# A change to a kernel

A Trainium2 kernel in raw Bass. Each change is traced through the code before it is run; then its result is given, and at the end why.

## The inputs

From the reference program:

~~~python
D_MODEL = 1024
BATCH = 1
SEQ = 256
DEPTH = 2
DEC_BATCH = 1
DEC_SEQ = 64
PAST_LEN = 256
CHUNK = 64
D_MIX = D_MODEL
CONV_DIM = D_MIX // 2
CONV_W = 3
GLA_HEADS = 4
GLA_DV = D_MIX - CONV_DIM
GLA_HEAD_V = GLA_DV // GLA_HEADS
GLA_HEAD_K = GLA_HEAD_V // 2
GLA_QK = GLA_HEADS * GLA_HEAD_K
GATE_RANK = 16
GATE_TEMP = 16.0
D_FF = 3584
N_EXPERTS = 8
TOP_K = 2
N_DENSE = (DEPTH + 1) // 2
N_MOE = DEPTH // 2
ALPHA = (2 * DEPTH) ** 0.25
BETA = (8 * DEPTH) ** -0.25
LN_EPS = 1e-5
IN_COLS = 3 * CONV_DIM + 2 * GLA_QK + 2 * GLA_DV + GATE_RANK
IN_SPLITS = (CONV_DIM, 2 * CONV_DIM, 3 * CONV_DIM, 3 * CONV_DIM + GLA_QK, 3 * CONV_DIM + 2 * GLA_QK,
             3 * CONV_DIM + 2 * GLA_QK + GLA_DV, 3 * CONV_DIM + 2 * GLA_QK + 2 * GLA_DV)
kernel_name = "hymba_conv_gla_deepnorm_stream_step"
_drawn_inputs = setup_inputs
def setup_inputs(seed: int = 0) -> dict:
    key = jax.random.key(seed)
    ks = jax.random.split(key, 24)
    f32 = jnp.float32
    def nrm(k, shape, scale):
        return jax.random.normal(k, shape, f32) * scale
    return {
        "x_prompt": nrm(ks[0], (BATCH, SEQ, D_MODEL), 1.0),
        "x_sample": nrm(ks[1], (DEC_BATCH, DEC_SEQ, D_MODEL), 1.0),
        "cache_conv": nrm(ks[2], (DEPTH, DEC_BATCH, CONV_W - 1, CONV_DIM), 1.0),
        "state_gla": nrm(ks[3], (DEPTH, DEC_BATCH, GLA_HEADS, GLA_HEAD_K, GLA_HEAD_V), 0.5),
        "ln_mix_g": 1.0 + nrm(ks[4], (DEPTH, D_MODEL), 0.02),
        "ln_mix_b": nrm(ks[5], (DEPTH, D_MODEL), 0.02),
        "w_in": nrm(ks[6], (DEPTH, D_MODEL, IN_COLS), D_MODEL ** -0.5),
        "w_alpha2": nrm(ks[7], (DEPTH, GATE_RANK, GLA_QK), GATE_RANK ** -0.5),
        "b_alpha": nrm(ks[8], (DEPTH, GLA_QK), 0.1),
        "conv_w": nrm(ks[9], (DEPTH, CONV_W, CONV_DIM), CONV_W ** -0.5),
        "gla_norm_g": 1.0 + nrm(ks[10], (DEPTH, GLA_HEAD_V), 0.02),
        "w_out": nrm(ks[11], (DEPTH, D_MIX, D_MODEL), BETA * D_MIX ** -0.5),
        "ln_ffn_g": 1.0 + nrm(ks[12], (DEPTH, D_MODEL), 0.02),
        "ln_ffn_b": nrm(ks[13], (DEPTH, D_MODEL), 0.02),
        "ffn_w_gate": nrm(ks[14], (N_DENSE, D_MODEL, D_FF), D_MODEL ** -0.5),
        "ffn_w_up": nrm(ks[15], (N_DENSE, D_MODEL, D_FF), D_MODEL ** -0.5),
        "ffn_w_down": nrm(ks[16], (N_DENSE, D_FF, D_MODEL), BETA * D_FF ** -0.5),
        "moe_router": nrm(ks[17], (N_MOE, D_MODEL, N_EXPERTS), D_MODEL ** -0.5),
        "moe_w_gate": nrm(ks[18], (N_MOE, N_EXPERTS, D_MODEL, D_FF), D_MODEL ** -0.5),
        "moe_w_up": nrm(ks[19], (N_MOE, N_EXPERTS, D_MODEL, D_FF), D_MODEL ** -0.5),
        "moe_w_down": nrm(ks[20], (N_MOE, N_EXPERTS, D_FF, D_MODEL), BETA * D_FF ** -0.5),
    }
def setup_inputs(seed=0):
    import zlib
    import numpy as np
    out = dict(_drawn_inputs(seed))
    spreads = {}
    factors = {'gla_norm_g': 6.596}
    for name, (base, spread) in spreads.items():
        noise = np.random.default_rng([zlib.crc32(name.encode()), seed]).standard_normal(out[name].shape)
        drawn = base * np.exp(spread * noise) if base else spread * noise
        out[name] = jnp.asarray(drawn.astype(out[name].dtype))
    for name, factor in factors.items():
        out[name] = (out[name] * factor).astype(out[name].dtype)
    return out
~~~

## The kernel

This version passes the check below. Parts that the changes do not touch are left out, as marked.

~~~python
from contextlib import ExitStack
import concourse.bass as bass
from concourse import mybir
F32 = mybir.dt.float32
F32R = mybir.dt.float32r
I32 = mybir.dt.int32
ALU = mybir.AluOpType
ACT = mybir.ActivationFunctionType
AXX = mybir.AxisListType.X
P = 128
UNIT = 2048
RAW = 6
SPLIT = 3
# ... lines 14 to 16 left out
def hybrid_stream_step(nc, x_prompt, x_sample, cache_conv, state_gla, ln_mix_g, ln_mix_b, w_in, w_alpha2,
# ... lines 18 to 20 left out
    DEPTH, D, IN_COLS = w_in.shape
    SEQ, DEC = x_prompt.shape[1], x_sample.shape[1]
    T = SEQ + DEC
    _, _, HEADS, DK, DV = state_gla.shape
    CONV_W, CONV = conv_w.shape[1:]
    RANK = w_alpha2.shape[1]
    F = ffn_w_gate.shape[2]
    E = moe_router.shape[2]
    ALPHA = (2 * DEPTH) ** 0.25
    GATE_TEMP = 16.0
    CHUNK = 64
    KT = D // P
    TT = -(-T // P)
# ... lines 34 to 38 left out
    CT = CONV // P
# ... lines 40 to 60 left out
    assert PER_CHUNK % RAW == 0 and PER_CHUNK % SPLIT == 0
    assert U_IN[1] == U_FFN + PER_CHUNK * FC
    MORE = 4
    BASE = E // 2 - 1
    STATIC = 2 * BASE
    SLOTS = STATIC + MORE + 2
# ... lines 67 to 79 stand in the diff
            if last and c == PC - 1:
                steps += [("down", c - 1, 0), ("T", c, 0), ("down", c - 1, 1)]
            elif c == PC - 1:
# ... lines 83 to 97 stand in the diff
            return ctx.enter_context(nc.sbuf_tensor(name, shape, dt))
        def sem(name):
            return ctx.enter_context(nc.semaphore(name))
        raw = sb("raw", [P, RAW * UNIT])
        whi = sb("whi", [P, SPLIT * UNIT], F32R)
        wlo = sb("wlo", [P, SPLIT * UNIT], F32R)
# ... lines 104 to 107 left out
        before = sb("before", [P, P])
# ... lines 109 to 121 left out
        u_mem = sb("u_mem", [P, CT * (T + 2 * (CONV_W - 1))])
# ... lines 123 to 153 left out
        v_tok = sbm("v_tok", [P, TT, HEADS * DV])
        kd_tok = sbm("kd_tok", [P, TT * HEADS * DK])
# ... lines 156 to 193 left out
        y_2 = sbx(rows_b, "y_2", [P, TT, D])
# ... lines 195 to 209 left out
        sbl("xg_rest", [P, KT * 4 * P - 2 * D])
        sg = sbl("sg", [P, 2, 512])
# ... lines 212 to 217 stand in the diff
        ident_r = sbl("ident_r", [P, P], F32R)
        ys = sbl("ys", [P, D])
# ... lines 220 to 255 left out
        sq_sums = sbl("sq_sums", [P, 2, TT])
        neg_mean = sbl("neg_mean", [P, TT])
        eps_1 = sbl("eps_1", [P, TT])
# ... lines 259 to 264 left out
        ps = [ctx.enter_context(nc.psum_tensor(f"ps{b}", [P, 512], F32)) for b in range(8)]
        raw_landed = [sem(f"raw_landed{r}") for r in range(RAW)]
        hi_ready, lo_ready, unit_used = sem("hi_ready"), sem("lo_ready"), sem("unit_used")
        prm_landed, small_landed, state_landed, half_landed = (sem(n) for n in (
            "prm_landed", "small_landed", "state_landed", "half_landed"))
        x_landed = [[sem(f"x_landed{h}_{t}") for t in range(TT)] for h in range(2)]
        const_step, const_ready = sem("const_step"), sem("const_ready")
        lr_split = sem("lr_split")
        prm_turned, prm_ready, x_turned = sem("prm_turned"), sem("prm_ready"), sem("x_turned")
        x_ready, xh_ready, xl_ready = sem("x_ready"), sem("xh_ready"), sem("xl_ready")
        tile_done = sem("tile_done")
        summed, sq_summed, squared, mean_done, msq_done, mean_sq, var_step, ln_var, rstd_ready, centered, scaled = (
            sem(n) for n in ("summed", "sq_summed", "squared", "mean_done", "msq_done", "mean_sq", "var_step", "ln_var",
                             "rstd_ready", "centered", "scaled"))
        by_layer = lambda name: [sem(f"{name}{l}") for l in range(DEPTH)]
# ... lines 280 to 287 stand in the diff
            by_layer(n) for n in ("cv_step", "y_conv", "yh_ready", "yl_ready", "r_ready"))
        col_hi, col_lo, nmr_ready, x_unit, x_norm = (sem(n) for n in ("col_hi", "col_lo", "nmr_ready", "x_unit", "x_norm"))
        tile_scaled, tile_shifted = sem("tile_scaled"), sem("tile_shifted")
        d_silu, d_hid, d_hh, d_hl, d_added = (sem(n) for n in ("d_silu", "d_hid", "d_hh", "d_hl", "d_added"))
        mean_copied, turned_in = sem("mean_copied"), sem("turned_in")
        lg_turned, cleared = sem("lg_turned"), sem("cleared")
        lg_done, xt_done, xth_ready, xtl_ready, rt_step, rt_exp, pos_done, ctl_ready = (sem(n) for n in (
            "lg_done", "xt_done", "xth_ready", "xtl_ready", "rt_step", "rt_exp", "pos_done",
            "ctl_ready"))
# ... lines 297 to 302 stand in the diff
            "y_parked", "last_parked", "rows_known", "acc_ready", "combined", "acc_hi_ready",
            "acc_lo_ready"))
        x_cleared, x_filled, slots_known, x_sent, x_back = (sem(n) for n in (
            "x_cleared", "x_filled", "slots_known", "x_sent", "x_back"))
        y_fetched = [[sem(f"y_fetched{m}_{t}") for t in range(TT)] for m in range(2)]
        gT_hi_ready = sem("gT_hi_ready")
        r_tok, sum_ready, mean_tok, mean_ready, sq_tok, ln_tok, rs_ready, z_ready = (sem(n) for n in (
            "r_tok", "sum_ready", "mean_tok", "mean_ready", "sq_tok", "ln_tok", "rs_ready", "z_ready"))
        y_ready, y_stored, stored = sem("y_ready"), sem("y_stored"), sem("stored")
# ... lines 312 to 315 left out
        def part(t, n, ring, h):
            return flat(t, n, ring)[:, UNIT // 2 * h:UNIT // 2 * h + UNIT // 2]
        def upto(n, i, per):
            return n if i is None else i * per + n
# ... lines 320 to 325 left out
        BUSY = {"x lands": 5, "x tile": 2, "first unit": 1, "norm": 4, "router norm": 15, "logits": 3, "first gather": 5}
        RT_LOGITS, RT_SEL, RT_DIFF = 2, 11, 23
        XT_ORDER = [0, 2, 4, 1, 3, 5]
# ... lines 329 to 334 stand in the diff
        EARLY = 2
        neg_mean_x = kd_tok[:, 0:T]
# ... lines 337 to 357 left out
        def _(sp):
            def load(n, src, a, i=None, per=0):
                if n >= RAW:
                    sp.wait_ge(lo_ready, upto(2 * (n - RAW + 1), i, 2 * per))
                sp.dma_start(slot(raw, n, RAW, a), src).then_inc(raw_landed[n % RAW], 16)
# ... lines 363 to 428 left out
            pairs = sp.value_load(ctl[0:1, N_AT:N_AT + 1], min_val=BASE, max_val=BASE + MORE // 2)
# ... lines 430 to 443 left out
        def _(pool):
# ... lines 445 to 478 left out
            pool.memset(v_tok[CHUNK:P, TT - 1, :], 0.0).then_inc(const_ready, 1)
# ... lines 480 to 487 left out
            for l in range(DEPTH):
# ... lines 489 to 496 left out
                if l == 0:
# ... lines 498 to 503 left out
                    pool.dma_start(y_park[fill:SLOTS * P, :], ffn_w_down[0, 0:SLOTS * P - fill, :]
                                   ).then_inc(y_parked, 16)
                    add_bias(1, o_ffn_b, 1.0)
            pool.wait_ge(unit_used, 2 * (U_OUT[1] + UNITS_OUT))
            for n, rows_of in enumerate((xt_hi[TOK[2]:P, 2, :].bitcast(F32), xt_lo[TOK[2]:P, 2, :].bitcast(F32),
                                         acc[TOK[2]:P, 2, :], gT_hi[:, T:TT * P].bitcast(F32),
                                         gT_lo[:, T:TT * P].bitcast(F32))):
# ... lines 511 to 516 stand in the diff
            def park(i, a, parked):
                pool.wait_ge(ys_ready, upto(2 * a + 3, i, 4))
                row = 2 * P * i + P * a if isinstance(i, int) else pool.snap(i * (2 * P) + a * P)
                pool.dma_start(y_park[bass.ds(row, P), :], ys[:]).then_inc(parked, 16)
# ... lines 521 to 531 left out
            def load_rows(i):
                for a in range(2):
                    row = 2 * P * i + P * a if isinstance(i, int) else pool.snap(i * (2 * P) + a * P)
                    pool.dma_start(x_rows[:, a, :], x_park[bass.ds(row, P), :]).then_inc(x_back, 16)
            def fetch(m, y):
                for t in range(TT):
                    n = TOK[t]
                    pool.indirect_dma_start(out=y[0:n, t, :], out_offset=None, in_=y_park[:, :],
                                            in_offset=bass.IndirectOffsetOnAxis(ap=row_i[0:n, m, t:t + 1], axis=0)
                                            ).then_inc(y_fetched[m][t], 16)
            park(0, 0, y_parked)
            send_rows()
# ... lines 544 to 561 stand in the diff
            def split_product(out, pairs, start, stop):
                for j, (wh, wl, hi, lo) in enumerate(pairs):
                    pe.matmul(out, wh, hi, start=start and j == 0, stop=False)
                    pe.matmul(out, wh, lo, start=False, stop=False)
                    mm = pe.matmul(out, wl, hi, start=False, stop=stop and j == len(pairs) - 1)
                return mm
            def two_tiles(n, wait_input, order=range(KT), hi=None, lo=None, wide=T, between={}):
                for j, k in enumerate(order):
# ... lines 570 to 572 left out
                    for half in range(2):
                        cols = slice(P * half, P * half + P)
                        pair = (slot(whi, n, SPLIT, KT)[:, k, cols], slot(wlo, n, SPLIT, KT)[:, k, cols],
# ... lines 576 to 640 left out
            def mixer(l):
# ... lines 642 to 648 left out
                def turn_kv():
                    pe.wait_ge(gate_dve[l], GD_KD)
                    for t in range(TT):
                        for h in range(PAIRS):
                            at = (t % 2) * 256 + P * h
# ... lines 654 to 672 stand in the diff
                            mm = pe.matmul(ps[4 + par][:, P * n:P * n + P], kg[r, pair, P * t:P * t + P],
                                           proj[r, TQ + pair, P * t:P * t + P], start=True, stop=True)
                            if n == 2 * PAIRS - 1:
                                mm.then_inc(score_done[l], 1)
# ... lines 677 to 686 left out
                def states():
                    pe.wait_ge(score_read[l], 2)
                    for n in range(PAIRS):
                        for par in range(2):
                            r = slice(DK * par, DK * par + DK)
                            mm = pe.matmul(ps[4 + par][0:DEC, CHUNK * n:CHUNK * n + CHUNK], kg[r, n, 2 * P:T],
# ... lines 693 to 699 stand in the diff
                                mm = head_state(2 * t + par, h, ps[6 + par], t * 256)
                                if t == LAST // 2 - 1 and h == HEADS - 1:
                                    mm.then_inc(ds_done[l], 1)
                    pe.wait_ge(score_read[l], 3)
                    chunk_state(LAST, ps[4], 0).then_inc(ds_done[l], 1)
                def outputs():
                    pe.wait_ge(st_step[l], ST_STEPS)
                    pe.wait_ge(score_read[l], 4)
# ... lines 708 to 776 left out
            def dense_mixer():
                def chunk(c, first=False, last=False):
# ... lines 779 to 811 left out
                    for m in range(4):
                        pairs = [(slot(whi, n, SPLIT, 4)[:, k, P * m:P * m + P],
# ... lines 814 to 828 left out
            def router():
# ... lines 830 to 853 left out
                for g in range(GATHERS):
# ... lines 855 to 857 left out
                    if g >= 2:
                        pe.wait_ge(job_read, g - 1)
                    gather(g, ps[6 + g % 2])
            def gather(g, bank):
                for kk in range(2):
                    k = 2 * g + kk
                    for n, xt in enumerate((xt_hi, xt_lo)):
                        for t in range(TT):
                            mm = pe.matmul(bank[:, 2 * P * kk:2 * P * kk + 2 * P], xt[:, t, P * k:P * k + P],
                                           pick[:, t, :, :].rearrange("p a s -> p (a s)"),
# ... lines 868 to 883 stand in the diff
                        for j in range(4):
                            k = 4 * half + j
                            if j % 2 == 0:
                                pe.wait_ge(lo_ready, upto(2 * n + j // 2 + 1, i, 2 * PER_PAIR))
                            wh, wl = slot(whi, n, SPLIT, 4)[:, j, :], slot(wlo, n, SPLIT, 4)[:, j, :]
# ... lines 889 to 894 left out
                    elif part == "down" and steps is FINAL and c == PC - 1:
                        if half == 0:
# ... lines 897 to 909 stand in the diff
                            k = 2 * half + j
                            pe.wait_ge(lo_ready, upto(2 * n + j + 1, i, 2 * PER_PAIR))
                            for hT, ws in ((hT_hi, (whi, wlo)), (hT_lo, (whi,))):
                                for w in ws:
                                    for d in range(2):
                                        mm = pe.matmul(ps[4 + d][:], hT[:, c % 2, k, :],
                                                       slot(w, n, SPLIT, 2)[:, j, 512 * d:512 * d + 512],
                                                       start=fc == 0 and k == 0 and hT is hT_hi and w is whi,
                                                       stop=fc == FC - 1 and k == 3 and hT is hT_lo)
# ... lines 919 to 925 stand in the diff
                            pe.wait_ge(m_hid, upto(c + 2, i, PC))
                            for f in range(4):
                                mm = pe.transpose(bank[:, P * f:P * f + P], hm[:, c % 2, P * f:P * f + P], ident[:])
                            mm.then_inc(job_done, 1)
                        elif part == "GT":
# ... lines 931 to 934 left out
                            mm.then_inc(job_done, 1)
                        else:
# ... lines 937 to 942 left out
                            mm.then_inc(job_done, 1)
# ... lines 944 to 950 left out
            def last_down(i, n):
                pe.wait_ge(lo_ready, upto(2 * (n + 2), i, 2 * PER_PAIR))
# ... lines 953 to 980 left out
            turned = {}
            mixer(0)
# ... lines 983 to 989 stand in the diff
            with pe.Fori(2, pairs) as i:
                pair(i, PAIR)
            pair(pairs, FINAL)
            combine()
        @block.scalar
        def _(act):
            def round_unit(n, i=None, per=0):
                act.wait_ge(raw_landed[n % RAW], upto(16 * (n // RAW + 1), i, 16 * (per // RAW)))
                if n < U_MOE:
                    if n >= SPLIT:
                        act.wait_ge(unit_used, upto(2 * (n - SPLIT + 1), i, 2 * per))
                    act.activation(flat(whi, n, SPLIT), flat(raw, n, RAW), ACT.Copy).then_inc(hi_ready, 2)
                    return
                for h in range(2):
                    act.wait_ge(unit_used, upto(2 * (n - SPLIT) + h + 1, i, 2 * per))
                    act.activation(part(whi, n, SPLIT, h), part(raw, n, RAW, h), ACT.Copy).then_inc(hi_ready, 1)
            def round_half(n, h):
                act.wait_ge(raw_landed[n % RAW], 16 * (n // RAW + 1))
                act.wait_ge(unit_used, 2 * (n - SPLIT + 1))
                act.activation(part(whi, n, SPLIT, h), part(raw, n, RAW, h), ACT.Copy).then_inc(hi_ready, 1)
# ... lines 1010 to 1012 left out
            for h, landed in enumerate((half_landed, raw_landed[0])):
                for k in range(KT // 2 * h, KT // 2 * h + KT // 2):
                    act.wait_ge(x_turned, k + 1)
                    act.activation(xh[:, k, 0:T], ps[X_BANK[k]][:, 0:T], ACT.Copy).then_inc(xh_ready, 1)
                act.wait_ge(landed, 16)
                act.activation(part(whi, 0, SPLIT, h), part(raw, 0, RAW, h), ACT.Copy).then_inc(hi_ready, 1)
            round_unit(1)
            act.wait_ge(small_landed, 16 * SMALL_LOADS)
            act.activation(w_parts[:, :, :, 0:RANK], w_lr, ACT.Copy).then_inc(lr_split, 1)
# ... lines 1022 to 1065 left out
            def mixer(l):
                def low_rank():
                    if l == 0:
                        act.wait_ge(prm_turned, 1)
                        act.activation(prm[:], ps[5][:, 0:N_PRM], ACT.Copy).then_inc(prm_ready, 1)
                    act.wait_ge(lr_done, l + 1)
                    act.activation(lrT[:], ps[4][0:LRC, 0:T], ACT.Copy).then_inc(lr_ready, 1)
# ... lines 1073 to 1090 left out
                    act.activation(gc, gc, ACT.Exp, scale=1.0 / GATE_TEMP).then_inc(gate_act[l], 1)
                def read_v():
# ... lines 1093 to 1103 stand in the diff
                def squares():
                    act.preload_act_table_set(LOG_EXP)
# ... lines 1106 to 1118 left out
                def round_y(order):
                    def run():
                        for k in order:
# ... lines 1122 to 1125 left out
                            act.activation(y_hi(k), og_tile(k), ACT.Copy).then_inc(yh_ready[l], 1)
# ... lines 1127 to 1130 left out
                if l == 0:
                    hooks[4] = [lambda: act.activation(xh[:, :, T:W], columns(), ACT.Copy).then_inc(col_hi, 1)]
# ... lines 1133 to 1172 left out
            def dense_mixer():
                def chunk(c, first=False, last=False):
                    for j in range(PER_CHUNK):
# ... lines 1176 to 1183 left out
                        for half in range(2):
# ... lines 1185 to 1191 left out
                            else:
                                act.wait_ge(d_hid, upto(2 * q + half + 1, c, 4))
                                act.activation(hh[:, 2 * q + half, :], hid[:, half, 0:T], ACT.Copy).then_inc(d_hh, 1)
# ... lines 1195 to 1205 left out
            def router():
# ... lines 1207 to 1217 left out
                for g in range(GATHERS):
                    act.wait_ge(job_done, g + 1)
# ... lines 1220 to 1227 left out
                act.activation(ident_r[:], ident[:], ACT.Copy).then_inc(ys_ready, 1)
            def hi_of_pair(g, bank):
                act.activation(xg[:, 2 * g:2 * g + 2, 0, :], bank[:].rearrange("p (k s) -> p k s", k=2), ACT.Copy
# ... lines 1231 to 1238 stand in the diff
                        if second and part == "up" and half and c in (2, 4, 6):
                            act.wait_ge(x_sent, 16 * 2 * TT)
                            act.activation(acc[:, c // 2 - 1, :], acc[:, c // 2 - 1, :], ACT.Copy, scale=ALPHA
                                           ).then_inc(acc_ready, 1)
                        if not (first and unit == 1) and (not last or unit + AHEAD <= PER_PAIR):
                            round_unit(n + AHEAD, i, PER_PAIR)
                        if part == "gate" and half:
                            act.wait_ge(unit_used, upto(2 * (n + 1), i, 2 * PER_PAIR))
                            act.wait_ge(m_hid, upto(max(0, c - 1) + 1, i, PC))
                            act.activation(sg[:, c % 2, :], ps[2 * (c % 2)][:], ACT.Silu).then_inc(m_silu, 1)
                        if last and part == "up" and half and c >= PC - TT:
                            t = c - (PC - TT)
                            act.wait_ge(combined, TT + t + 1)
                            act.activation(acc_hi[:, t, :], acc[:, t, :], ACT.Copy).then_inc(acc_hi_ready, 1)
                        if last and part == "down" and c == PC - 1 and half == 0:
                            act.preload_act_table_set(LOG_EXP)
                        if part == "down" and half and c % FC == FC - 1:
                            a = c // FC
                            if last and a:
                                for d in range(2):
                                    act.wait_ge(ys_done, d + 1)
                                    act.activation(ys_hi[:, 512 * d:512 * d + 512], ps[4 + d][:], ACT.Copy,
                                                   accum_out=ys_sums[:, d:d + 1]).then_inc(ys_hi_ready, 1)
                                continue
                            act.wait_ge(unit_used, upto(2 * (n + 1), i, 2 * PER_PAIR))
                            act.wait_ge(y_parked, upto(16 * a + 16, i, 32))
                            for d in range(2):
                                act.activation(ys[:, 512 * d:512 * d + 512], ps[4 + d][:], ACT.Copy
                                               ).then_inc(ys_ready, 1)
# ... lines 1268 to 1274 stand in the diff
                    elif part == "GT":
                        act.activation(gT_hi[:, 0:T], bank[:, 0:T], ACT.Copy).then_inc(gT_hi_ready, 1)
                    else:
                        hi_of_pair(c, bank)
            def final_norm():
                for d in range(2):
                    for t in range(TT):
# ... lines 1282 to 1285 left out
                        act.activation(hm[0:n, (TT * d + t) % 2, :], ps[OUT_BANKS[t][d]][0:n, :], ACT.Square,
                                       accum_out=sq_sums[0:n, d, t:t + 1]).then_inc(sq_tok, 1)
                for t in range(TT):
                    n = TOK[t]
                    act.wait_ge(sum_ready, 2 + t + 1)
                    act.activation(rs_tok[0:n, t:t + 1], eps_1[0:n, t:t + 1], ACT.Ln, bias=cst[0:n, 0:1],
# ... lines 1292 to 1294 left out
                                   ).then_inc(rs_ready, 1)
            mixer(0)
# ... lines 1297 to 1303 stand in the diff
            with act.Fori(2, pairs) as i:
                pair(i, PAIR)
            pair(pairs, FINAL)
            final_norm()
        @block.vector
        def _(dve):
            def rest_unit(n, i=None, per=0):
                if n < U_MOE:
                    dve.wait_ge(hi_ready, upto(2 * (n + 1), i, 2 * per))
                    dve.tensor_tensor(flat(wlo, n, SPLIT), flat(raw, n, RAW), flat(whi, n, SPLIT).bitcast(F32),
                                      ALU.subtract).then_inc(lo_ready, 2)
                    return
                for h in range(2):
                    dve.wait_ge(hi_ready, upto(2 * n + h + 1, i, 2 * per))
                    dve.tensor_tensor(part(wlo, n, SPLIT, h), part(raw, n, RAW, h), part(whi, n, SPLIT, h).bitcast(F32),
                                      ALU.subtract).then_inc(lo_ready, 1)
            def rest_halves(n):
                for h in range(2):
                    dve.wait_ge(hi_ready, 2 * n + h + 1)
                    dve.tensor_tensor(part(wlo, n, SPLIT, h), part(raw, n, RAW, h), part(whi, n, SPLIT, h).bitcast(F32),
                                      ALU.subtract).then_inc(lo_ready, 1)
# ... lines 1325 to 1334 left out
            def rest_of_first(h):
                dve.wait_ge(hi_ready, h + 1)
                dve.tensor_tensor(part(wlo, 0, SPLIT, h), part(raw, 0, RAW, h), part(whi, 0, SPLIT, h).bitcast(F32),
                                  ALU.subtract).then_inc(lo_ready, 1)
# ... lines 1339 to 1414 left out
            def mixer(l):
# ... lines 1416 to 1419 left out
                def log_gates():
                    dve.wait_ge(gate_act[l], 4)
                    dve.scalar_tensor_tensor(out=ga[:], in0=ga[:], scalar=0.0, in1=gc, op0=ALU.min,
                                             op1=ALU.subtract).then_inc(gate_dve[l], 1)
# ... lines 1424 to 1427 left out
                def gated_qk():
# ... lines 1429 to 1436 left out
                    dve.tensor_tensor(gc.rearrange("p h (c t) -> p h c t", t=CHUNK),
                                      b[:, :, :, CHUNK - 1:CHUNK].to_broadcast([P, PAIRS, NCH, CHUNK]), b,
                                      ALU.subtract).then_inc(gate_dve[l], 1)
                def kd():
                    dve.wait_ge(gate_act[l], 7)
# ... lines 1442 to 1451 stand in the diff
                        for t in range(2):
                            mm = dve.copy_predicated(
                                score[:, t, par::2, :], causal[:].unsqueeze(1).to_broadcast([P, 2, P]),
                                ps[4 + par][:, 256 * t:256 * t + 256].rearrange("p (h i) -> p h i", h=2))
                        mm.then_inc(score_read[l], 1)
                def state_chain():
                    for par in range(2):
                        dve.wait_ge(score_done[l], 3 + par)
# ... lines 1460 to 1463 left out
                        ).then_inc(score_read[l], 1)
# ... lines 1465 to 1470 left out
                    for c in range(1, LAST):
                        dve.wait_ge(st_step[l], done)
                        for h in range(PAIRS):
                            at = (c // 2) * 256 + DV * h
                            last = CHUNK * c + CHUNK - 1
# ... lines 1476 to 1611 left out
            def dense_mixer():
# ... lines 1613 to 1629 left out
                def chunk(c, first=False, last=False):
                    for j in range(PER_CHUNK):
# ... lines 1632 to 1648 left out
                        else:
                            for m in range(4):
                                if m == 3 or j == 4 and not last:
                                    dve.wait_ge(unit_used, upto(2 * (n + 1), c, 2 * PER_CHUNK))
                                else:
                                    dve.wait_ge(tile_done, upto(TD_FFN + 4 + m + 1 + (3 if last and j == 5 else 0), c, TD_CHUNK))
# ... lines 1655 to 1677 left out
            def router():
                n = 0
                def xt_rest(first, end):
                    for m in range(first, end):
# ... lines 1682 to 1685 left out
                        dve.tensor_tensor(xt_lo[0:TOK[t], t, cols], ps[XT_BANK[j]][0:TOK[t], :],
                                          xt_hi[0:TOK[t], t, cols].bitcast(F32), ALU.subtract).then_inc(xtl_ready, 1)
# ... lines 1688 to 1690 left out
                def step(ins):
                    nonlocal n
                    n += 1
                    ins.then_inc(rt_step, 1)
# ... lines 1695 to 1701 stand in the diff
                step(dve.tensor_copy(lgT, ps[0][0:E, 0:T]))
                assert n == RT_LOGITS
                dve.wait_ge(lg_turned, 1)
# ... lines 1705 to 1802 left out
            def rows_of_tokens(c, step):
# ... lines 1804 to 1844 left out
                elif c == 4:
                    for t in range(TT):
                        ins = dve.tensor_scalar(pick_g[:, t, :], slot_no[:], qpos[:, t, E - 1:E], comb[:, t, E - 1:E],
                                                ALU.is_equal, ALU.mult)
                    ins.then_inc(rows_known, 1)
            def combine(m, y, t):
                n = TOK[t]
                dve.wait_ge(acc_ready, 3 * TT)
                dve.wait_ge(y_fetched[m][t], 16)
                if m:
                    dve.wait_ge(combined, t + 1)
                dve.scalar_tensor_tensor(out=acc[0:n, t, :], in0=y[0:n, t, :], scalar=gate_at[0:n, m, t:t + 1],
                                         in1=acc[0:n, t, :], op0=ALU.mult, op1=ALU.add,
# ... lines 1858 to 1865 stand in the diff
                        if not (first and unit == 1) and (not last or unit + AHEAD <= PER_PAIR):
                            rest_unit(n + AHEAD, i, PER_PAIR)
                        if part == "up" and half:
                            dve.wait_ge(unit_used, upto(2 * (n + 1), i, 2 * PER_PAIR))
                            dve.wait_ge(m_silu, upto(c + 1, i, PC))
                            dve.tensor_tensor(hm[:, c % 2, :], sg[:, c % 2, :], ps[2 * (c % 2) + 1][:], ALU.mult
                                              ).then_inc(m_hid, 1)
                            if first:
                                tables(c, step)
                                rows_of_tokens(c - 8, step)
                            if last:
                                if 3 <= c < 3 + TT:
                                    combine(0, y_1, c - 3)
                                elif 9 <= c < 9 + TT:
                                    combine(1, y_2, c - 9)
                            if last and c >= PC - TT:
                                t = c - (PC - TT)
                                dve.wait_ge(acc_hi_ready, t + 1)
                                dve.tensor_tensor(acc_lo[:, t, :], acc[:, t, :], acc_hi[:, t, :].bitcast(F32), ALU.subtract
                                                  ).then_inc(acc_lo_ready, 1)
                        continue
                    bank = ps[6 + job % 2]
                    job += 1
                    if part == "T":
                        turns += 1
                        dve.wait_ge(hT_hi_ready, upto(turns, i, PC))
                        dve.tensor_tensor(hT_lo[:, c % 2, :, :].rearrange("p f s -> p (f s)"), bank[:],
                                          hT_hi[:, c % 2, :, :].rearrange("p f s -> p (f s)").bitcast(F32), ALU.subtract
                                          ).then_inc(job_read, 1)
                    elif part == "GT":
                        dve.wait_ge(gT_hi_ready, 1)
                        dve.tensor_tensor(gT_lo[:, 0:T], bank[:, 0:T], gT_hi[:, 0:T].bitcast(F32), ALU.subtract
                                          ).then_inc(job_read, 1)
                    else:
                        dve.wait_ge(xg_hi_ready, upto(GATHERS + c + 1, i, GATHERS))
                        lo_of_pair(c, bank)
            def final_norm():
# ... lines 1903 to 1923 left out
                def less_mean():
# ... lines 1925 to 1928 left out
                    dve.tensor_tensor(eps_1[:], eps_1[:], sq_sums[:, 0, :], ALU.add).then_inc(mean_ready, 1)
# ... lines 1930 to 1958 left out
                    finished(2, cols, 1)
            mixer(0)
# ... lines 1961 to 1967 stand in the diff
            with dve.Fori(2, pairs) as i:
                pair(i, PAIR, step)
            pair(pairs, FINAL, step)
# ... lines 1971 to 1974 left out
def kernel(**inputs):
# ... lines 1976 to 1980 left out
    for name in _INS:
        a = np.ascontiguousarray(inputs[name])
        arrays[f"in_{name}"] = a
        args.append(nc.dram_tensor(f"in_{name}", a.shape, mybir.dt.from_np(a.dtype), kind="ExternalInput").ap())
# ... lines 1985 to 1989 left out
    for i, shape in enumerate(shapes):
        args.append(nc.dram_tensor(f"out_{i}", shape, F32, kind="ExternalOutput").ap())
# ... lines 1992 to 1994 left out
~~~

## The check

Each version is built for the chip and then run in the instruction-level simulator with its race detector on. The run must end, and the outputs must be finite and agree with the reference within bounds. A version can fail by a data race, a semaphore race, a deadlock, NaN or inf, wrong values, a read of memory that it has not written, or a refusal by the build. The simulator fills memory that was never written with NaN and refuses most reads of bytes that still belong to an earlier tile. The race detector takes semaphore waits and drains, with what follows from them, as order. Queue order serves between TensorE's matmuls and transposes, except in the row-tile case below; on another engine it does not order a compute instruction's write after an earlier compute instruction's read, whatever the distance. It also counts as data races, when nothing orders them, two engines on one PSUM bank and 32-partition quadrant, reads included; two matmuls from different row tiles of one tiling mode into one bank and quadrant; and two Pool instructions in which different Q7 cores both read or both write the same 16 partitions, the cores being counted from each operand's start partition. A wait on an engine's compute instruction covers its earlier compute instructions. Most reads of SBUF or PSUM bytes last written under another tensor's name are refused, padding included.

## Change 1, to the kernel above

~~~diff
--- before.py
+++ after.py
@@ -67,13 +67,16 @@
     ROOM = SLOTS - STATIC
     SRC = 2 * E + 2
     PC = 2 * FC
-    def pair_steps(last):
+    TURNED = range(1, PC - 1)
+    def pair_steps(first=False, last=False):
         steps = []
         for c in range(PC):
             steps.append(("gate", c, 0))
-            if c:
+            if c == 1 or c and first:
                 steps.append(("T", c - 1, 0))
             steps.append(("gate", c, 1))
+            if c > 1 and not first:
+                steps.append(("R", c - 1, 0))
             if last and c == 6:
                 steps.append(("GT", 0, 0))
             steps += [("up", c, 0), ("up", c, 1)]
@@ -83,15 +86,22 @@
                 steps += [("X", 0, 0), ("X", 1, 0), ("down", c - 1, 0), ("T", c, 0), ("X", 2, 0),
                           ("down", c - 1, 1), ("X", 3, 0)]
             elif c:
-                steps += [("down", c - 1, 0), ("down", c - 1, 1)]
+                steps.append(("down", c - 1, 0))
+                if not first:
+                    steps.append(("Z", c, 0))
+                steps.append(("down", c - 1, 1))
         return steps + [("down", PC - 1, 0), ("down", PC - 1, 1)]
-    PAIR, FINAL = pair_steps(False), pair_steps(True)
-    UNITS = [s for s in PAIR if s[0] in ("gate", "up", "down")]
-    assert UNITS == [s for s in FINAL if s[0] in ("gate", "up", "down")]
+    def units_of(steps):
+        return [s for s in steps if s[0] in ("gate", "up", "down")]
+    def jobs_of(steps):
+        return sum(s[0] in ("T", "X", "GT") for s in steps)
+    FIRST, PAIR, FINAL = pair_steps(first=True), pair_steps(), pair_steps(last=True)
+    UNITS = units_of(PAIR)
+    assert UNITS == units_of(FINAL) == units_of(FIRST)
     PER_PAIR = len(UNITS)
-    PER_JOBS = len(PAIR) - PER_PAIR
-    LAST_JOBS = len(FINAL) - PER_PAIR
-    assert PER_PAIR % RAW == 0 and PER_PAIR % SPLIT == 0 and PER_JOBS % 2 == 0
+    PER_JOBS = jobs_of(PAIR)
+    PER_TURNS = len(TURNED)
+    assert PER_PAIR % RAW == 0 and PER_PAIR % SPLIT == 0 and PER_JOBS % 2 == 0 and jobs_of(FIRST) % 2 == 0
     ctx = ExitStack()
     with ctx:
         def sb(name, shape, dt=F32):
@@ -212,6 +222,8 @@
         hm = sbl("hm", [P, 2, 512])
         hT_hi = sbl("hT_hi", [P, 2, 4, P], F32R)
         hT_lo = sbl("hT_lo", [P, 2, 4, P], F32R)
+        hz = u_mem[:, 0:4 * P]
+        hT = u_mem[:, 4 * P:8 * P].rearrange("p (f s) -> p f s", f=4)
         pick = sbl("pick", [P, TT, 2, P], F32R)
         gT_hi = sbl("gT_hi", [P, TT * P], F32R)
         gT_lo = sbl("gT_lo", [P, TT * P], F32R)
@@ -280,8 +292,8 @@
         lr_done, lr_ready, z_done, o_read, ms_done, silu_done, rows_ready, rows_turned, rowsT_ready = (sem(n) for n in (
             "lr_done", "lr_ready", "z_done", "o_read", "ms_done", "silu_done", "rows_ready", "rows_turned", "rowsT_ready"))
         proj_ready, gate_act, gate_dve = (by_layer(n) for n in ("proj_ready", "gate_act", "gate_dve"))
-        kd_turned, v_turned, kd_read, v_read, score_done, score_read = (by_layer(n) for n in (
-            "kd_turned", "v_turned", "kd_read", "v_read", "score_done", "score_read"))
+        kd_turned, v_turned, kd_read, v_read = (sem(n) for n in ("kd_turned", "v_turned", "kd_read", "v_read"))
+        score_done, score_read = (by_layer(n) for n in ("score_done", "score_read"))
         ds_done, st_step, o_done, o_sq, ms_act, og_step = (by_layer(n) for n in (
             "ds_done", "st_step", "o_done", "o_sq", "ms_act", "og_step"))
         cv_step, y_conv, yh_ready, yl_ready, r_ready = (
@@ -297,6 +309,7 @@
         pick_ready, xg_hi_ready, gb_landed = sem("pick_ready"), sem("xg_hi_ready"), sem("gb_landed")
         job_done, job_read, m_silu, m_hid, hT_hi_ready = (sem(n) for n in (
             "job_done", "job_read", "m_silu", "m_hid", "hT_hi_ready"))
+        hz_ready, hT_copied, hT_lo_ready = sem("hz_ready"), sem("hT_copied"), sem("hT_lo_ready")
         ys_ready, ys_done, ys_hi_ready, ys_lo_ready = (sem(n) for n in (
             "ys_ready", "ys_done", "ys_hi_ready", "ys_lo_ready"))
         y_parked, last_parked, rows_known, acc_ready, combined, acc_hi_ready, acc_lo_ready = (sem(n) for n in (
@@ -329,6 +342,7 @@
         XT_BANK = {0: 6, 2: 7, 4: 3, 1: 4, 3: 5, 5: 2}
         SMALL_LOADS = 4
         GATHERS = KT // 2
+        FIRST_JOB = GATHERS + jobs_of(FIRST) - PER_JOBS
         OUT_BANKS = [(0, 1), (2, 3), (6, 7)]
         N_AT = 4
         Y_ORDER = [4, 5, 6, 7, 0, 1, 2, 3]
@@ -511,6 +525,7 @@
                 if n:
                     pool.wait_ge(cleared, n)
                 pool.memset(rows_of, 0.0).then_inc(cleared, 1)
+            pool.memset(neg_mean[:], 0.0).then_inc(hT_copied, PER_TURNS)
             pool.wait_ge(y_parked, 16)
             pool.wait_ge(ctl_ready, 1)
             pairs = pool.value_load(ctl[0:1, N_AT:N_AT + 1], min_val=BASE, max_val=BASE + MORE // 2)
@@ -544,18 +559,41 @@
             load_rows(1)
             park(0, 1, y_parked)
             pool.wait_ge(y_parked, 48)
-            with pool.Fori(1, pairs) as i:
-                park(i, 0, y_parked)
-                load_rows(pool.snap(i + 1))
+            def turn_blocks(c, i):
+                pool.wait_ge(hz_ready, upto(c, i, PER_TURNS))
+                pool.wait_ge(hT_lo_ready, upto(c - 1, i, PER_TURNS))
+                pool.nop(nofuse=True)
+                z = hz.rearrange("p (f j s) -> p f j s", f=4, j=4)
+                for j in range(4):
+                    for q in range(4):
+                        ins = pool.tensor_copy(hT[32 * j:32 * j + 32, :, 32 * q:32 * q + 32], z[32 * q:32 * q + 32, :, j, :])
+                ins.then_inc(hT_copied, 1)
+            def pair(i):
+                for c in TURNED:
+                    turn_blocks(c, i)
+                    if c == 7:
+                        park(i, 0, y_parked)
+                    if c == 8:
+                        load_rows(i + 1 if isinstance(i, int) else pool.snap(i + 1))
                 park(i, 1, y_parked)
                 pool.wait_ge(y_parked, upto(48, i, 32))
+            pair(1)
+            with pool.Fori(2, pairs) as i:
+                pair(i)
             pool.wait_ge(rows_known, 1)
             fetch(0, y_1)
-            park(pairs, 0, last_parked)
-            pool.wait_ge(last_parked, 16)
-            fetch(1, y_2)
             for t in range(TT):
-                pool.wait_ge(y_fetched[1][t], 16)
+                pool.wait_ge(y_fetched[0][t], 16)
+            for c in TURNED:
+                turn_blocks(c, pairs)
+                if c == 7:
+                    park(pairs, 0, last_parked)
+                    pool.wait_ge(hT_copied, upto(c + 1, pairs, PER_TURNS))
+                    pool.nop(nofuse=True)
+                    pool.wait_ge(last_parked, 16)
+                    fetch(1, y_2)
+                    for t in range(TT):
+                        pool.wait_ge(y_fetched[1][t], 16)
             pool.wait_ge(stored, 16 * LAYER_STORES * DEPTH)
         @block.tensor
         def _(pe):
@@ -654,19 +692,19 @@
                             mm = pe.transpose(ps[4 + t // 2][0:TOK[t], at:at + P],
                                               proj[:, TK + h, P * t:P * t + TOK[t]], ident[:])
                         if t >= TT - 2:
-                            mm.then_inc(kd_turned[l], 1)
+                            mm.then_inc(kd_turned, 1)
                     pe.wait_ge(proj_ready[l], TV + VT)
                     for t in range(2):
                         for h in range(VT):
                             mm = pe.transpose(ps[6 + t][:, P * h:P * h + P], proj[:, TV + h, P * t:P * t + P],
                                               ident[:])
-                        mm.then_inc(v_turned[l], 1)
+                        mm.then_inc(v_turned, 1)
                 def scores():
-                    pe.wait_ge(v_read[l], 1)
+                    pe.wait_ge(v_read, 3 * l + 1)
                     for h in range(VT):
                         mm = pe.transpose(ps[6][0:DEC, P * h:P * h + P], proj[:, TV + h, 2 * P:T], ident[:])
-                    mm.then_inc(v_turned[l], 1)
-                    pe.wait_ge(kd_read[l], 2)
+                    mm.then_inc(v_turned, 1)
+                    pe.wait_ge(kd_read, 2 * l + 2)
                     for n, (t, pair) in enumerate((t, pair) for t in range(2) for pair in range(PAIRS)):
                         for par in range(2):
                             r = slice(DK * par, DK * par + DK)
@@ -693,7 +731,7 @@
                                            proj[r, TQ + n, 2 * P:T], start=True, stop=True)
                             if n == PAIRS - 1:
                                 mm.then_inc(score_done[l], 1)
-                    pe.wait_ge(v_read[l], 3)
+                    pe.wait_ge(v_read, 3 * l + 3)
                     for t in range(LAST // 2):
                         for h in range(HEADS):
                             for par in range(2):
@@ -868,16 +906,18 @@
                                            start=n == 0 and t == 0, stop=n == 1 and t == TT - 1)
                 mm.then_inc(job_done, 1)
             def pair(i, steps, first=False):
-                unit, job = 0, GATHERS
+                unit, job, per_jobs = 0, *((GATHERS, jobs_of(FIRST)) if first else (FIRST_JOB, PER_JOBS))
                 for part, c, half in steps:
                     a, fc = c // FC, c % FC
+                    if part in ("Z", "R"):
+                        continue
                     if first and (part, c, half) == ("gate", 1, 0):
                         pe.wait_ge(acc_ready, 2 * TT)
                     if part in ("gate", "up"):
                         n = U_MOE + unit
                         unit += 1
                         if part == "gate" and c == 0:
-                            pe.wait_ge(job_read, upto(GATHERS if half else GATHERS - 2, i, PER_JOBS))
+                            pe.wait_ge(job_read, upto(job if half else job - 2, i, per_jobs))
                         if half == 0 and part == "gate":
                             pe.wait_ge(m_hid, upto(max(0, c - 1) + 1, i, PC))
                         bank = ps[2 * (c % 2) + (part == "up")]
@@ -897,13 +937,16 @@
                             pe.wait_ge(m_hid, upto(PC + 1, i, PC))
                             kept(0)
                             kept(1)
-                            pe.wait_ge(job_read, upto(turned[c], i, PER_JOBS))
+                            pe.wait_ge(job_read, upto(turned[c], i, per_jobs))
                             last_down(i, U_MOE + unit)
                     elif part == "down":
                         n = U_MOE + unit
                         unit += 1
                         if half == 0:
-                            pe.wait_ge(job_read, upto(turned[c], i, PER_JOBS))
+                            if first or c not in TURNED:
+                                pe.wait_ge(job_read, upto(turned[c], i, per_jobs))
+                            else:
+                                pe.wait_ge(hT_lo_ready, upto(c, i, PER_TURNS))
                             if fc == 0:
                                 pe.wait_ge(ys_ready, upto(2 * a + 1, i, 4))
                         for j in range(2):
@@ -919,7 +962,7 @@
                             mm.then_inc(unit_used, 1)
                     else:
                         bank = ps[6 + job % 2]
-                        pe.wait_ge(job_read, upto(job - 1, i, PER_JOBS))
+                        pe.wait_ge(job_read, upto(job - 1, i, per_jobs))
                         job += 1
                         if part == "T":
                             turned[c] = job
@@ -983,7 +1026,7 @@
             dense_mixer()
             mixer(1)
             router()
-            pair(0, PAIR, first=True)
+            pair(0, FIRST, first=True)
             pe.wait_ge(ctl_ready, 1)
             pairs = pe.value_load(ctl[0:1, N_AT:N_AT + 1], min_val=BASE, max_val=BASE + MORE // 2)
             pair(1, PAIR)
@@ -1093,11 +1136,11 @@
                     if l:
                         act.wait_ge(x_filled, 16 * SLOTS)
                     for t in range(2):
-                        act.wait_ge(v_turned[l], t + 1)
-                        act.activation(v_tok[:, t, :], ps[6 + t][:], ACT.Copy).then_inc(v_read[l], 1)
+                        act.wait_ge(v_turned, 3 * l + t + 1)
+                        act.activation(v_tok[:, t, :], ps[6 + t][:], ACT.Copy).then_inc(v_read, 1)
                 def read_v_sample():
-                    act.wait_ge(v_turned[l], 3)
-                    act.activation(v_tok[0:DEC, TT - 1, :], ps[6][0:DEC, :], ACT.Copy).then_inc(v_read[l], 1)
+                    act.wait_ge(v_turned, 3 * l + 3)
+                    act.activation(v_tok[0:DEC, TT - 1, :], ps[6][0:DEC, :], ACT.Copy).then_inc(v_read, 1)
                 def silu():
                     act.wait_ge(proj_ready[l], TG + VT)
                     act.activation(proj[:, TG:TG + VT, :], proj[:, TG:TG + VT, :], ACT.Silu).then_inc(silu_done, 1)
@@ -1231,8 +1274,14 @@
                                ).then_inc(xg_hi_ready, 1)
             def pair(i, steps, first=False, second=False):
                 last = steps is FINAL
-                unit, job = 0, GATHERS
+                unit, job, per_jobs = 0, *((GATHERS, jobs_of(FIRST)) if first else (FIRST_JOB, PER_JOBS))
                 for part, c, half in steps:
+                    if part == "Z":
+                        continue
+                    if part == "R":
+                        act.wait_ge(hT_copied, upto(c, i, PER_TURNS))
+                        act.activation(hT_hi[:, c % 2, :, :], hT, ACT.Copy).then_inc(hT_hi_ready, 1)
+                        continue
                     if part in ("gate", "up", "down"):
                         n = U_MOE + unit
                         unit += 1
@@ -1268,7 +1317,7 @@
                         continue
                     bank = ps[6 + job % 2]
                     job += 1
-                    act.wait_ge(job_done, upto(job, i, PER_JOBS))
+                    act.wait_ge(job_done, upto(job, i, per_jobs))
                     if part == "T":
                         act.activation(hT_hi[:, c % 2, :, :].rearrange("p f s -> p (f s)"), bank[:], ACT.Copy
                                        ).then_inc(hT_hi_ready, 1)
@@ -1297,7 +1346,7 @@
             dense_mixer()
             mixer(1)
             router()
-            pair(0, PAIR, first=True)
+            pair(0, FIRST, first=True)
             act.wait_ge(ctl_ready, 1)
             pairs = act.value_load(ctl[0:1, N_AT:N_AT + 1], min_val=BASE, max_val=BASE + MORE // 2)
             pair(1, PAIR, second=True)
@@ -1442,10 +1491,10 @@
                     k = proj[:, TK:TK + PAIRS, :]
                     dve.tensor_tensor(k, k, gc, ALU.mult).then_inc(gate_dve[l], 1)
                 def read_kd():
-                    dve.wait_ge(kd_turned[l], 1)
-                    dve.tensor_copy(kd_tok[:, 0:512], ps[4][:]).then_inc(kd_read[l], 1)
-                    dve.wait_ge(kd_turned[l], 2)
-                    dve.tensor_copy(kd_tok[0:DEC, 512:768], ps[5][0:DEC, 0:256]).then_inc(kd_read[l], 1)
+                    dve.wait_ge(kd_turned, 2 * l + 1)
+                    dve.tensor_copy(kd_tok[:, 0:512], ps[4][:]).then_inc(kd_read, 1)
+                    dve.wait_ge(kd_turned, 2 * l + 2)
+                    dve.tensor_copy(kd_tok[0:DEC, 512:768], ps[5][0:DEC, 0:256]).then_inc(kd_read, 1)
                 def mask_scores():
                     for par in range(2):
                         dve.wait_ge(score_done[l], par + 1)
@@ -1695,7 +1744,8 @@
                     dve.wait_ge(rt_step, n)
                     return n
                 dve.wait_ge(stored, 16 * LAYER_STORES * DEPTH)
-                dve.memset(sq_sums[:], 0.0)
+                dve.memset(sq_sums[:], 0.0).then_inc(hz_ready, PER_TURNS)
+                dve.memset(eps_1[:], 0.0).then_inc(hT_lo_ready, PER_TURNS)
                 dve.memset(acc_sum[:], 0.0).then_inc(m_hid, 1)
                 step(dve.memset(lg[:], 0.0))
                 dve.wait_ge(lg_done, 1)
@@ -1858,8 +1908,19 @@
                                          accum_out=acc_sum[0:n, t:t + 1] if m else None).then_inc(combined, 1)
             def pair(i, steps, step, first=False):
                 last = steps is FINAL
-                unit, job, turns = 0, GATHERS, 0
+                unit, job, turns = 0, GATHERS if first else FIRST_JOB, 0
                 for part, c, half in steps:
+                    if part == "Z":
+                        dve.wait_ge(m_hid, upto(c + 2, i, PC))
+                        dve.wait_ge(hT_copied, upto(c - 1, i, PER_TURNS))
+                        dve.transpose(hz, hm[:, c % 2, :]).then_inc(hz_ready, 1)
+                        continue
+                    if part == "R":
+                        turns += 1
+                        dve.wait_ge(hT_hi_ready, upto(turns, i, PC))
+                        dve.tensor_tensor(hT_lo[:, c % 2, :, :], hT, hT_hi[:, c % 2, :, :].bitcast(F32), ALU.subtract
+                                          ).then_inc(hT_lo_ready, 1)
+                        continue
                     if part in ("gate", "up", "down"):
                         n = U_MOE + unit
                         unit += 1
@@ -1961,7 +2022,7 @@
             dense_mixer()
             mixer(1)
             step = router()
-            pair(0, PAIR, step, first=True)
+            pair(0, FIRST, step, first=True)
             dve.wait_ge(ctl_ready, 1)
             pairs = dve.value_load(ctl[0:1, N_AT:N_AT + 1], min_val=BASE, max_val=BASE + MORE // 2)
             pair(1, PAIR, step)
~~~

### Trace

**Step 1: the hunks, in order.**
- `pair_steps(first, last)`: turns 1..PC-2 become "Z" (DVE transpose) and "R" (read) outside the first pair. FIRST, `PER_JOBS` and `PER_TURNS` are defined, and `LAST_JOBS` goes.
- `hz` and `hT` are views of `u_mem`, columns 0:512 and 512:1024.
- `kd_turned, v_turned, kd_read, v_read` become single semaphores.
- New semaphores are `hz_ready`, `hT_copied` and `hT_lo_ready`, and `FIRST_JOB` is added.
- Pool: a memset of `neg_mean` adds `PER_TURNS` to `hT_copied`. `turn_blocks` makes 16 copies. Pair 1 is unrolled before `Fori(2, pairs)`, and the final pair gets its own sequence.
- PE: `mixer(1)` waits are renumbered, job counts changed, and `down` waits on `hT_lo_ready`.
- ACT: "R" copies `hT` to `hT_hi`, with job counts changed.
- DVE: memsets of `sq_sums` and `eps_1` carry the base counts. "Z" and "R" are added.

**Step 2: step lists.** F = 3584, and with `hm` 512 wide FC = 7, so PC = 14 and TURNED = 1..12. `PER_TURNS` = 12. PAIR holds T0, Z1..Z12, R1..R12, T13 and X0..X3. Jobs are 14 + 4 = 18 in FIRST, 2 + 4 = 6 in PAIR and 3 in FINAL. `FIRST_JOB` = 4 + 18 - 6 = 16. For i = 1 the base is 6 + 16 = 22 = 4 + 18, which matches the jobs already done. Both bases are the same on PE, ACT and DVE, so the `ps[6 + job % 2]` choice agrees across engines.

**Step 3: merged semaphores.** `kd_turned` gets two increments a layer (t >= TT-2), against waits 2l+1 and 2l+2. `v_turned` gets 2 + 1, against 3l+1, 3l+2 and 3l+3. `v_read` gets three and `kd_read` two, against 3l+1, 3l+3 and 2l+2. The printed counts agree. Any use in left-out lines cannot be checked.

**Step 4: is the transpose right?** DVE transposes 32×32 blocks, which the Trainium skill's VectorE page gives as its only form. Hence hz[32q+a, 128f+32j+s] = hm[32q+s, 128f+32j+a]. The Pool copy puts z[32q+a, f, j, s] at hT[32j+a, f, 32q+s], the full transpose per f. Both operands are [32, 4, 32] in SBUF. The 16 outputs are disjoint. Every operand starts at a multiple of 32 and spans 32 partitions, so each 16-partition group meets the same core in all of them. `u_mem` has 4 × 324 = 1296 columns, enough for 1024.

**Step 5: does `hm` get overwritten under Z?** DVE writes `hm[c % 2]` again at up c+2. R(c) stands at step c+1, where DVE waits `hT_hi_ready`. ACT raised that after `hT_copied` c, which Pool raised after `hz_ready` c. That chain orders the transpose's read before the write. Z's own read waits `m_hid` 14i + c + 2, the count after up c, since the router's memset gave 1.

**Step 6: `hT_hi` and `hT_lo` reuse.** ACT's R(c) follows its gate (c+1, 1) wait on `unit_used` 2(n+1), which covers PE's down(c-2). The earlier DVE reader, R(c-2), is covered because Pool waited `hT_lo_ready` c-1. DVE's write to `hT_lo` follows `hT_hi_ready` and so inherits the PE order. T13 and the next T0 are ordered through PE, which waited `hT_lo_ready` for downs 11 and 12.

**Step 7: counts of the three new semaphores.** DVE starts `hz_ready` and `hT_lo_ready` at 12, and Pool starts `hT_copied` at 12. FIRST adds nothing. Pair 1 adds one per turn, so after turn c of pair i each stands at 12 + 12(i-1) + c = 12i + c. `upto(c, i, PER_TURNS)` is exactly that. First trip (i = 1, c = 1): Pool waits `hz_ready` 13 and `hT_lo_ready` 12, then sets `hT_copied` to 13. ACT waits 13. Middle (c = 7): 19. Last (c = 12): 24. Z(1) waits `hT_copied` 12, already present.

**Step 8: can Pool stall in pair 1 or the loop?** At c = 7 it has copied turn 7, then `park(i, 0)` waits `ys_ready` 4i + 3. ACT raises this from down 6 in step 7, which needs R(6), not later turns. At c = 8 it loads rows. Turn 8 then serves R(8) in step 9. `park(i, 1)` follows turn 12, and down 13 uses T13 through PE. The loop moves on.

**Step 9: the final pair on Pool.** The text is `if c == 7: park(pairs, 0, last_parked)` and then `pool.wait_ge(hT_copied, upto(c + 1, pairs, PER_TURNS))`. With c = 7 this asks for 12·pairs + 8. By step 7 the count after `turn_blocks(7, pairs)` is 12·pairs + 7. Could anything else supply the missing one? `hT_copied` is new here, and its increments are the `neg_mean` memset (12) and the end of `turn_blocks` (1), both on Pool. The eighth increment comes from `turn_blocks(8, pairs)`, which stands after this wait in the same Pool stream. Pool waits for its own future instruction.

**Step 10: is the base perhaps one higher?** The first turn would need c = 0, but TURNED starts at 1, and T0 increments `job_read`, not `hT_copied`. Pair 0 makes no copies. With pairs = 3: 12 from the memset, 24 from pairs 1 and 2, and 7 in the final pair give 43. The wait asks 36 + 8 = 44. No value of `pairs` alters the difference of one.

**Step 11: what then stops.** ACT's R(8) waits 12·pairs + 8. DVE's R(8) waits for ACT, and PE's down 8 waits `hT_lo_ready`. Nothing frees Pool.

**Step 12: an earlier hazard.** The `neg_mean` memset on Pool follows the `unit_used` wait and the earlier memsets, while DVE waits `stored` before its adjacent `sq_sums` memset. What those bytes held before is in left-out allocations, so no race is shown there.

**Step 13: weighing.** The transpose, the buffer reuse and the job arithmetic hold. The Pool wait of the final pair is short by one on every schedule. The possible race of step 12 has no printed support. The forecast is a hang in the final pair, with Pool waiting on `hT_copied`.

Verdict before the run: it deadlocks (chance of passing: 3 in 100).

### Result

The version deadlocked.

~~~text
DeadlockException: Deadlock detected!
simulate(): machine quiescent with 7 timeline(s) still parked — deadlock:
  Core 0: PL waits for an instruction of its own.
  The program has branches, so an instruction said to be still to come may never run.
  Core 0: PL is stuck at I-2557 (EventSemaphore, just before kernel.py:554): hT_copied (Sem218) is 43 and must be >= 44. PL I-2589 (TensorCopy, kernel.py:569) would add 1, but comes 25 instructions after this wait, on the same engine; 4 more instructions would add to it.
  Core 0: PE is stuck at I-11118 (RegisterAlu, just before kernel.py:958): hT_lo_ready (Sem219) is 43 and must be >= 44. DVE I-18876 (TensorTensor, kernel.py:1921) would add 1, but DVE is stuck at it; 4 more instructions would add to it.
  Core 0: DVE is stuck at I-18876 (TensorTensor, kernel.py:1921): hT_hi_ready (Sem216) is 50 and must be >= 51. ACT I-14997 (Activation, kernel.py:1283) would add 1, but ACT is stuck at it; 5 more instructions would add to it.
  Core 0: SP is stuck at I-1594 (DMACopy, kernel.py:376): lo_ready (Sem107) is 764 and must be >= 766. DVE I-18880 (TensorTensor, kernel.py:1367) would add 1, but comes 2 instructions after I-18876, where DVE is stuck; 55 more instructions would add to it.
  Core 0: ACT is stuck at I-14997 (Activation, kernel.py:1283): hT_copied (Sem218) is 43 and must be >= 44. PL I-2589 (TensorCopy, kernel.py:569) would add 1, but comes 25 instructions after I-2557, where PL is stuck; 4 more instructions would add to it.
~~~

## Trying a fix

Steps 9 and 10 found this fault: with `pairs` = 3 the Pool wait asks 36 + 8 = 44 while `hT_copied` (Sem218) stands at 43. The 44th increment is turn 8's, Pool's own I-2589, 25 instructions later. The wait has to count turn `c`, which precedes it.

~~~diff
--- before.py
+++ after.py
@@ -589,5 +589,5 @@
                 if c == 7:
                     park(pairs, 0, last_parked)
-                    pool.wait_ge(hT_copied, upto(c + 1, pairs, PER_TURNS))
+                    pool.wait_ge(hT_copied, upto(c, pairs, PER_TURNS))
                     pool.nop(nofuse=True)
                     pool.wait_ge(last_parked, 16)
~~~

The wait now asks 12·pairs + 7, which turn 7 supplies, and still places the fetch into `y_2` after that turn's copies. Turn 8 then follows and frees ACT, DVE, PE and SP. The other printed counts of the three new semaphores use `c` or `c - 1` correctly. The remaining risk is a race or a wrong value in the final pair, which the hang hid, or in left-out aliases of `y_2`; a pass is likely. Chance of passing: 88 in 100.

The patched version passed the check.

The run confirms that the count of turn `c` ends the hang and that the final pair finishes without a race or a wrong value; the patched version was not run on a chip. The patch cures the fault, gives up no part of the change, and still waits for turn 7's copies before `fetch(1, y_2)`. No run shows whether that wait is needed at all.

## Why change 1 failed

An in-order engine cannot pass a wait that only its own later instruction meets. The rule comes from the message and the code. Before the change Pool went from `park(pairs, 0, last_parked)` straight to the wait on `last_parked`, whose increment comes from a DMA already issued. On a chip the wait on `hT_copied` would hang too, as only Pool raises that semaphore and the missing increment stands after the wait; the Trainium skill's page on debugging hangs names unsatisfiable waits as a cause.

The trace in hindsight. Step 9 decided it by listing both sources of `hT_copied` beside the threshold; steps 10 and 11 gave the figures and the chain of engines that the message shows. Step 3 left uses of the merged semaphores in left-out lines open, and step 12 left the earlier contents of `neg_mean` and `sq_sums` open. The patched version keeps both hunks and shows no fault there in the simulator, which says nothing about the chip. Steps 4 to 7, on the transpose, `hm`, `hT_hi` and the counts, are supported the same way.

To carry over. When a change adds or alters a semaphore wait on an engine that also raises that semaphore, count the increments issued before the wait in that stream and those that other engines can give without it, base value included, and check that the threshold does not need a later one of the same engine. Do so for code peeled off a loop as well as for the loop body.
